# A change to a kernel

A Trainium2 kernel in Tile for eight cores. Each change is traced through the code before it is run; then its result is given, and at the end why.

## The inputs

From the reference program:

~~~python
D_MODEL = 2048
BATCH = 1
SEQ = 256
DEPTH = 1
MIX_W = D_MODEL // 2
DIFF_HEADS = 8
DIFF_HEAD_DIM = MIX_W // DIFF_HEADS // 2
DIFF_V_DIM = 2 * DIFF_HEAD_DIM
CONV_CH = MIX_W
CONV_WIDTH = 31
RET_HEADS = 8
RET_HEAD_DIM = MIX_W // RET_HEADS
N_BRANCH = 3
XATTN_HEADS = 4
XATTN_HEAD_DIM = D_MODEL // XATTN_HEADS
MEM_TOKENS = 256
FFN_HIDDEN = -(-8 * D_MODEL // (3 * 256)) * 256
ROPE_THETA = 10000.0
Q_BLOCK = 128
RET_CHUNK = 128
EPS = 1e-6
NEG_INF = -1e30
IN_SPLITS = [MIX_W, MIX_W, MIX_W,
             2 * CONV_CH,
             MIX_W, MIX_W, MIX_W, MIX_W,
             N_BRANCH * D_MODEL]
IN_COLS = sum(IN_SPLITS)
kernel_name = "hybrid_diffattn_conformer_retention_block"
_drawn_inputs = setup_float32
def setup_float32(seed: int = 0) -> dict:
    key = jax.random.key(0)
    ks = jax.random.split(key, 24)
    f32 = jnp.float32
    def nrm(k, shape, fan_in):
        return jax.random.normal(k, shape, f32) * fan_in ** -0.5
    def gain(k, shape):
        return 1.0 + 0.02 * jax.random.normal(k, shape, f32)
    return {
        "x": jax.random.normal(ks[0], (BATCH, SEQ, D_MODEL), f32),
        "mem": jax.random.normal(ks[1], (BATCH, MEM_TOKENS, D_MODEL), f32),
        "norm_mix": gain(ks[2], (DEPTH, D_MODEL)),
        "w_in": nrm(ks[3], (DEPTH, D_MODEL, IN_COLS), D_MODEL),
        "diff_lambda": 0.1 * jax.random.normal(ks[4], (DEPTH, 4, DIFF_HEAD_DIM), f32),
        "diff_subln": gain(ks[5], (DEPTH, DIFF_V_DIM)),
        "conv_w": nrm(ks[6], (DEPTH, CONV_WIDTH, CONV_CH), CONV_WIDTH),
        "conv_b": 0.02 * jax.random.normal(ks[7], (DEPTH, CONV_CH), f32),
        "conv_ln_g": gain(ks[8], (DEPTH, CONV_CH)),
        "conv_ln_b": 0.02 * jax.random.normal(ks[9], (DEPTH, CONV_CH), f32),
        "ret_gn_g": gain(ks[10], (DEPTH, MIX_W)),
        "w_branch": nrm(ks[11], (DEPTH, N_BRANCH, MIX_W, D_MODEL), MIX_W),
        "w_out": nrm(ks[12], (DEPTH, D_MODEL, D_MODEL), D_MODEL),
        "norm_xattn": gain(ks[13], (DEPTH, D_MODEL)),
        "norm_mem": gain(ks[14], (DEPTH, D_MODEL)),
        "xattn_wq": nrm(ks[15], (DEPTH, D_MODEL, D_MODEL), D_MODEL),
        "xattn_wkv": nrm(ks[16], (DEPTH, D_MODEL, 2 * D_MODEL), D_MODEL),
        "xattn_wo": nrm(ks[17], (DEPTH, D_MODEL, D_MODEL), D_MODEL),
        "norm_ffn": gain(ks[18], (DEPTH, D_MODEL)),
        "ffn_w13": nrm(ks[19], (DEPTH, D_MODEL, 2 * FFN_HIDDEN), D_MODEL),
        "ffn_w2": nrm(ks[20], (DEPTH, FFN_HIDDEN, D_MODEL), FFN_HIDDEN),
        "norm_final": gain(ks[21], (D_MODEL,)),
    }
def setup_float32(seed=0):
    import zlib
    import numpy as np
    out = dict(_drawn_inputs(seed))
    spreads = {}
    factors = {'norm_mix': 2.689,
     'diff_lambda': 8.0,
     'diff_subln': 5.912,
     'conv_b': 4.267,
     'conv_ln_g': 8.0,
     'conv_ln_b': 8.0,
     'ret_gn_g': 8.0,
     'norm_xattn': 8.0,
     'norm_mem': 8.0,
     'norm_ffn': 12.021,
     'norm_final': 7.615}
    for name, (base, spread) in spreads.items():
        noise = np.random.default_rng([zlib.crc32(name.encode()), seed]).standard_normal(out[name].shape)
        drawn = base * np.exp(spread * noise) if base else spread * noise
        out[name] = __import__('jax').numpy.asarray(drawn.astype(out[name].dtype))
    for name, factor in factors.items():
        out[name] = (out[name] * factor).astype(out[name].dtype)
    return out
def setup_inputs():
    return {k: jnp.asarray(v).astype(jnp.bfloat16) for k, v in setup_float32(0).items()}
~~~

## The kernel

This version passes the check below. Parts that the changes do not touch are left out, as marked.

~~~python
import math
import numpy as np
import ml_dtypes
import concourse.bass as bass
import concourse.tile as tile
from concourse import mybir
from concourse.replica_groups import get_cc_xor_peer_info
BF = mybir.dt.bfloat16
HF = mybir.dt.float16
F32 = mybir.dt.float32
ALU = mybir.AluOpType
ACTF = mybir.ActivationFunctionType
# ... lines 13 to 32 left out
def _tables():
    def bf(a):
        return np.asarray(a, np.float32).astype(ml_dtypes.bfloat16)
    ident = np.eye(128, dtype=np.float32)
# ... lines 37 to 54 left out
    packed = bf(np.concatenate([rot(32, 2), rot(64, 1), mask], 1))
# ... lines 56 to 64 left out
    return bf(ident), packed, trig, dec.reshape(1024, 256).astype(np.float16)
def kernel(tc, ins, outs):
# ... lines 67 to 70 left out
    trig_d = nc.inline_tensor(trign, name="c_trig")
    packed_d = nc.inline_tensor(packedn, name="c_packed")
    dec_d = nc.inline_tensor(decn, name="c_decay")
# ... lines 74 to 83 stand in the diff
        BIG = st.enter_context(tc.tile_pool(name="big", bufs=1))
        class P:
            @staticmethod
            def tile(shape, dtype, name):
                if name in OFF:
                    return BIG.tile(shape, dtype, name=name, offset=OFF[name])
                return P_.tile(shape, dtype, name=name)
        st.enter_context(tc.manual_schedule(engines={mybir.EngineType.PE, mybir.EngineType.Pool, mybir.EngineType.DVE, mybir.EngineType.Activation}))
        WK = st.enter_context(tc.tile_pool(name="wk", bufs=2))
        nhalf = P.tile([128, 4], F32, name="nhalf")
        nc.gpsimd.memset(nhalf[:], -0.5)
        def rsq(dst, src):
            nc.gpsimd.tensor_tensor(dst, src, nhalf[0:src.shape[0], 0:src.shape[1]], op=ALU.pow)
        PS = st.enter_context(tc.tile_pool(name="ps", bufs=1, space=bass.MemoryType.PSUM))
        def psA(shape, name, dtype=F32):
            return PS.tile(shape, dtype, name=name, tag="A", bufs=4)
        def psB(shape, name, dtype=F32):
            return PS.tile(shape, dtype, name=name, tag="B", bufs=2)
        def psC(shape, name, dtype=F32):
            return PS.tile(shape, dtype, name=name, tag="C", bufs=2)
        loads = []
        depth = [3]
        def load(dst, src, hold=None):
            d = nc.sync.dma_start(out=dst, in_=src)
            if hold is not None:
                tc.add_manual_dep(
                    d.ins, hold.ins.name,
                    mybir.DependencyInfo(mybir.DependencyClass.Sync, mybir.DependencyReason.DATA),
                    reason="exchange first",
                )
            if len(loads) >= depth[0]:
                tc.add_manual_dep(
                    d.ins, loads[-depth[0]].ins.name,
                    mybir.DependencyInfo(mybir.DependencyClass.Sync, mybir.DependencyReason.DATA),
                    reason="pace",
                )
            loads.append(d)
            return d
        xt = P.tile([128, 2, 2048], BF, name="xt")
        for t in range(2):
            load(xt[:, t, :], x[0, t * 128:(t + 1) * 128, :])
        ident = P.tile([128, 128], BF, name="ident")
        nc.scalar.dma_start(out=ident[:], in_=ident_d[:, :])
# ... lines 127 to 129 left out
        def colload(dst, col0, width, halves=2):
            ks = 16 // halves
            for hh in range(halves):
                load(
                    dst[:, hh * ks:(hh + 1) * ks, :],
# ... lines 135 to 142 stand in the diff
            colload(w_[:], 9216 + b * 2048, 256)
            wg.append(w_)
        sv = P.tile([32, 128], BF, name="sv")
        nc.sync.dma_start(out=sv[0:31, :], in_=ins["conv_w"][0, :, :])
        nc.sync.dma_start(out=sv[31:32, :], in_=ins["conv_b"][:, :])
# ... lines 148 to 157 stand in the diff
        nc.sync.dma_start(
# ... lines 159 to 171 stand in the diff
                self.ss = P.tile([128, 2], F32, name=f"{name}_ss")
                self.rc = P.tile([128, 2], F32, name=f"{name}_rc")
                self.s2 = P.tile([128, 2], F32, name=f"{name}_s2")
                self.junk = P.tile([128, 2048], BF, name=f"{name}_junk")
                self.out = P.tile([128, 2, 2048], HF, name=f"{name}n")
            def squares(self, t):
                src, junk = self.src, self.junk
                c = slice(t, t + 1)
                if t < self.dve_tiles:
                    nc.scalar.activation(junk[:, 0:1024], src[:, t, 0:1024], ACTF.Square, scale=2048 ** -0.5, accum_out=self.ss[:, c])
                    nc.vector.scalar_tensor_tensor(junk[:, 1024:2048], in0=src[:, t, 1024:2048], scalar=1.0 / 2048, in1=src[:, t, 1024:2048],
                                                   op0=ALU.mult, op1=ALU.mult, accum_out=self.s2[:, c])
                else:
                    nc.scalar.activation(junk[:], src[:, t, :], ACTF.Square, scale=2048 ** -0.5, accum_out=self.ss[:, c])
            def rstd(self, t):
                c = slice(t, t + 1)
                if t < self.dve_tiles:
                    nc.vector.tensor_scalar(self.rc[:, c], self.ss[:, c], self.s2[:, c], EPS, op0=ALU.add, op1=ALU.add)
                else:
                    nc.vector.tensor_scalar(self.rc[:, c], self.ss[:, c], EPS, None, op0=ALU.add)
                rsq(self.rc[:, c], self.rc[:, c])
            def scale(self, t):
# ... lines 194 to 211 left out
        wsrc = P.tile([128, 256], HF, name="wsrc")
# ... lines 213 to 218 left out
        warm(40, "warm0", wsrc)
        xnorm = Norm(xt, "x", 2)
        xn, rx = xnorm.out, xnorm.rc
        xnorm.squares(0)
        xnorm.rstd(0)
        xnorm.squares(1)
        xnorm.rstd(1)
        xnorm.scale(0)
        xnorm.scale(1)
        gcol = P.tile([128, 32], F32, name="gcol")
        pt = psC([128, 32], "pt_g", BF)
        nc.tensor.transpose(pt[:], gv[:], ident[0:32, 0:32])
        nc.vector.tensor_copy(gcol[:], pt[:])
        xT = P.tile([128, 16, 256], HF, name="xT")
        rms_T(xT, xn, 0, "x")
        for b in range(3):
            gload(b)
        def kload(dst, src, pieces=2):
            ks = 16 // pieces
            for hh in range(pieces):
# ... lines 239 to 245 stand in the diff
            load(memt[:, t, :], mem[0, t * 128:(t + 1) * 128, :])
        xs = P.tile([128, 2, 256], BF, name="xs")
        load(xs[:], x[0, :, bass.ds(pid * 256, 256)].rearrange("(t p) c -> p t c", p=128))
        wkv = P.tile([128, 16, 512], BF, name="wkv")
        def kvload(s_):
            for hh in range(2):
                load(wkv[:, hh * 8:hh * 8 + 8, s_ * 256:(s_ + 1) * 256],
                     ins["xattn_wkv"][0, hh * 1024:(hh + 1) * 1024, bass.ds(pid * 256 + s_ * 2048, 256)].rearrange("(k p) c -> p k c", p=128))
        depth[0] = 2
        kvload(0)
        wout = P.tile([128, 16, 256], BF, name="wout"); kload(wout[:], ins["w_out"][0, :, :])
        kvload(1)
        class Exchange:
            def __init__(self, outs, stream):
                self.ctx = tc.collective(replica_groups=GROUPS, shared_outs=outs, sems=len(outs), stream=stream)
                self.cc = self.ctx.__enter__()
            def gather(self, i, dst, src):
                inc = self.cc.remote_dma_broadcast_einops(dst, src, remote_sem=self.cc.sems[i], repeat="R p f -> S p R f")
                self.cc.wait_inc(self.cc.sems[i], inc, acquire=[dst])
            def swap(self, i, dst, mine):
                for arm in tc.SwitchCoreId([mybir.EngineType.Pool], n=128):
                    par = arm.logical % 2
                    peer = get_cc_xor_peer_info(arm.logical, 1)
# ... lines 269 to 359 stand in the diff
            for kb in range(t + 1):
                p = psB([128, 128], f"prs{t}{kb}")
                nc.tensor.matmul(p[:], lhsT=rkT[:, kb * 128:(kb + 1) * 128], rhs=rqT[:, t * 128:(t + 1) * 128], start=True, stop=True)
                s_ = WK.tile([128, 128], HF, name=f"rsc{t}{kb}", tag=f"rsc{kb}")
                d0 = 0 if kb == t else 128
                nc.vector.tensor_tensor(s_[:], p[:], dec[:, d0:d0 + 128], op=ALU.mult)
                sc.append(s_)
            return sc
# ... lines 368 to 374 stand in the diff
            nc.vector.bn_aggr(ba[:], bs[:])
            rs = WK.tile([128, 1], F32, name=f"rrs{t}", tag="rrs")
            nc.vector.tensor_scalar(rs[:], ba[:, 1:2], EPS, None, op0=ALU.add)
            rsq(rs[:], rs[:])
            return py, ba, rs
        def ret_norm(t, py, ba, rs):
            yn = WK.tile([128, 128], F32, name=f"ryn{t}", tag="ryn")
            nc.vector.tensor_scalar(yn[:], py[:], ba[:, 0:1], rs[:], op0=ALU.subtract, op1=ALU.mult)
            yb_ = WK.tile([128, 128], HF, name=f"ryb{t}", tag="ryb")
            nc.vector.scalar_tensor_tensor(yb_[:], in0=yn[:], scalar=0.5, in1=rgs[:, t, :], op0=ALU.mult, op1=ALU.mult)
            return yb_
        def ret_T(t, yb_):
# ... lines 387 to 393 stand in the diff
        pgate = {}
        def fill(n):
            for _ in range(n):
                b, c, hh = halves.pop(0)
                if hh == 0:
                    pgate[b, c] = psA([128, 256], f"pg{b}{c}")
                p = pgate[b, c]
                for k in range(hh * 8, hh * 8 + 8):
                    nc.tensor.matmul(p[:], lhsT=wg[b][:, k, c * 128:(c + 1) * 128], rhs=xT[:, k, :], start=k == 0, stop=k == 15)
                if hh == 1:
                    nc.scalar.activation(gth[:, b, c, :], p[:], ACTF.Tanh, scale=0.5)
        yaT = P.tile([128, 256], HF, name="yaT")
        def diff_scores(t):
            kw = (t + 1) * 128
            ps = [psB([128, 256], f"pds{t}{m}") for m in range(2)]
            for m, p in enumerate(ps):
# ... lines 410 to 422 left out
        def diff_weights(t, e, sm):
            nc.vector.reciprocal(sm[:], sm[:])
            dg = WK.tile([128, 2, 128], HF, name=f"ddg{t}", tag="ddg")
            nc.vector.tensor_scalar(dg[:, 0, :], ident16[:], sm[:, 0:1], None, op0=ALU.mult)
            nc.vector.tensor_scalar(dg[:, 1, :], ident16[:], sm[:, 1:2], nlam[:], op0=ALU.mult, op1=ALU.mult)
            return e, dg
        def diff_T(t, edg):
            e, dg = edg
            kw = (t + 1) * 128
            pT = psC([128, 256], f"pdwT{t}")
            for kb in range(t + 1):
                for m in range(2):
                    nc.tensor.matmul(pT[:, kb * 128:(kb + 1) * 128], lhsT=e[:, m, kb * 128:(kb + 1) * 128], rhs=dg[:, m, :], start=m == 0, stop=m == 1)
            wT = WK.tile([128, 256], HF, name=f"dwT{t}", tag="b", bufs=5)
            nc.vector.tensor_copy(wT[:, 0:kw], pT[:, 0:kw])
            return wT
# ... lines 439 to 445 stand in the diff
            nc.vector.tensor_scalar(s2[:], s2[:], 1.0 / 128, EPS, op0=ALU.mult, op1=ALU.add)
            rsq(s2[:], s2[:])
            return py, s2
        def diff_norm(t, py, s2):
            yn = WK.tile([128, 128], HF, name=f"dyn{t}", tag="dyn")
            nc.vector.tensor_scalar(yn[:], py[:], s2[:], None, op0=ALU.mult)
            return yn
        def diff_fin(t, yn):
            pT2 = psC([128, 128], f"pdyT{t}", HF)
            nc.tensor.transpose(pT2[:], yn[:], ident16[:])
            nc.scalar.activation(yaT[:, t * 128:(t + 1) * 128], pT2[:], ACTF.Copy, scale=sub8[:])
        def own_half(i):
            nc.vector.tensor_copy(PAIR[i][:, bass.ds(pid_dve % 2, 1)].rearrange("p r a b -> p (r a b)"),
# ... lines 459 to 464 left out
        def kv_v(t):
            p = psA([128, 256], f"pv{t}")
            for k in range(16):
                nc.tensor.matmul(p[:], lhsT=mT[:, k, t * 128:(t + 1) * 128], rhs=wkv[:, k, 256:512], start=k == 0, stop=k == 15)
            nc.scalar.copy(kvs[:, 2 + t, :], p[:])
        mparts, pbr = {}, {}
        def branch(t, b):
            ts_ = slice(t * 128, (t + 1) * 128)
            p = psA([128, 2, 128], f"pbr{t}{b}")
            for c in range(2):
                for R in range(8):
                    nc.tensor.matmul(p[:, c, :], lhsT=wb[:, b, R, c * 128:(c + 1) * 128], rhs=yall[:, b, R, ts_], start=R == 0, stop=R == 7)
            pbr[t, b] = p
        def finish(t, b):
            ts_ = slice(t * 128, (t + 1) * 128)
            p = pbr[t, b]
# ... lines 481 to 506 stand in the diff
        nc.vector.tensor_scalar_mul(sub8[:], scol[:, 35:36], 0.8)
        lp = P.tile([128, 2, 64], F32, name="lp")
        nc.vector.tensor_tensor(lp[:], dl[:, 0::2, :], dl[:, 1::2, :], op=ALU.mult)
        ls = P.tile([128, 2], F32, name="ls")
        nc.vector.tensor_reduce(ls[:], lp[:], axis=AX.X, op=ALU.add)
        le = P.tile([128, 2], F32, name="le")
# ... lines 513 to 518 stand in the diff
        cm2 = WK.tile([128, 2], F32, name="cm2")
        nc.vector.tensor_tensor(cm2[:], csm[:, 0:2], csm[:, 0:2], op=ALU.mult)
# ... lines 521 to 578 stand in the diff
        nc.vector.tensor_scalar_min(rcm[:], rx[:], 1.0)
        rc2 = P.tile([128, 2], F32, name="rc2")
        nc.vector.tensor_tensor(rc2[:], rcm[:], rcm[:], op=ALU.mult)
# ... lines 582 to 584 left out
        pb = psB([128, 256], "prxb")
        for t in range(2):
            nc.tensor.matmul(pb[:, t * 128:(t + 1) * 128], lhsT=rcm[:, t:t + 1].broadcast_to([128, 128]), rhs=identf[:], start=True, stop=True)
        grx = P.tile([128, 2, 256], F32, name="grx")
        for c in range(2):
            nc.vector.tensor_scalar(grx[:, c, :], pb[:], scol[:, 36 + c:37 + c], None, op0=ALU.mult)
        mnorm = Norm(memt, "m")
        fill(1)
# ... lines 593 to 605 stand in the diff
        for q4 in range(16):
            hh, s_, k0 = q4 // 8, q4 // 4 % 2, q4 % 4 * 4
            w13_parts.append((w13[:, k0:k0 + 4, s_ * HID + hh * 352:s_ * HID + (hh + 1) * 352],
                              ins["ffn_w13"][0, k0 * 128:(k0 + 4) * 128, bass.ds(pid * HID + s_ * 5632 + hh * 352, 352)]
                              .rearrange("(k p) c -> p k c", p=128)))
        def feed(n, hold=None):
            for _ in range(min(n, len(w13_parts))):
                load(*w13_parts.pop(0), hold=hold)
        PW = 264
        par_pe = pid_pe % 2
        def pack_pre(pay, val, gcols, name, factor=None):
            sq = WK.tile([128, 2, 128], BF, name=f"{name}_sq", tag="b", bufs=5)
            nc.scalar.activation(sq[:], val, ACTF.Square)
# ... lines 619 to 629 left out
        def wout_mm(t, mga, mid=None):
# ... lines 631 to 646 left out
        def q_mm(t, x1a):
# ... lines 648 to 659 left out
            sc = WK.tile([64, 1], F32, name=f"xsc{t}", tag="xsc")
# ... lines 661 to 679 left out
        def pT_(t, edg):
# ... lines 681 to 684 left out
            wT = WK.tile([128, 2, 64], HF, name=f"xwT{t}", tag="b", bufs=5)
# ... lines 686 to 696 left out
        def wo_mm(t, oa, x1, mid=None):
# ... lines 698 to 721 left out
        def ffn1(t, x2a, mid=None):
# ... lines 723 to 730 left out
            for hh in range(2):
# ... lines 732 to 740 left out
                th = P.tile([128, 352], F32, name=f"fth{t}{hh}")
# ... lines 742 to 759 left out
        def ffn2(t, aa, hi, lo, mid=None):
# ... lines 761 to 776 left out
            jk = WK.tile([128, 256], F32, name=f"fjk{t}", tag="f", bufs=8)
            nc.scalar.activation(jk[:], p[:], ACTF.Square, accum_out=pay[:, 256:258].bitcast(F32))
            final[0].gather(t, fa[t][:].bitcast(F32), pay[:].bitcast(F32))
            ss = WK.tile([128, 1], F32, name=f"gss{t}", tag="gss")
            nc.vector.tensor_reduce(ss[:], fa[t][:, :, 256:258].bitcast(F32).rearrange("p r o -> p (r o)"), axis=AX.X, op=ALU.add)
            nc.vector.tensor_scalar(ss[:], ss[:], 1.0 / 2048, EPS, op0=ALU.mult, op1=ALU.add)
            rsq(ss[:], ss[:])
            o = P.tile([128, 8, 256], BF, name=f"o{t}")
            for q4 in range(2):
                sl = slice(q4 * 4, q4 * 4 + 4)
                nc.vector.tensor_scalar(o[:, sl, :], fa[t][:, sl, 0:256], ss[:], None, op0=ALU.mult)
                nc.sync.dma_start(out=out[0, t * 128:(t + 1) * 128, q4 * 1024:(q4 + 1) * 1024],
                                  in_=o[:, sl, :].rearrange("p a b -> p (a b)"))
# ... lines 790 to 806 stand in the diff
        pr = psC([128, 2, 256], "pr", BF)
        for c in range(2):
            for t in range(2):
                nc.tensor.transpose(pr[:, c, t * 128:(t + 1) * 128], xs[:, t, c * 128:(c + 1) * 128], ident[:])
        nc.vector.tensor_copy(xres[:], pr[:])
        wq = P.tile([128, 16, 512], BF, name="wq"); kload(wq[:], ins["xattn_wq"][0, :, :], 4)
        wo = P.tile([128, 16, 256], BF, name="wo"); kload(wo[:], ins["xattn_wo"][0, :, :])
# ... lines 814 to 816 left out
        xm.close()
        x1s = [None, None]
        x1a = [P.tile([128, 8, PW], HF, name=f"x1a{t}") for t in range(2)]
# ... lines 820 to 863 left out
        gfin = P.tile([128, 256], BF, name="gfin")
        w2 = P.tile([128, 44, 256], BF, name="w2")
# ... lines 866 to 885 left out
~~~

## The check

Each version is built for the chip and then run in the instruction-level simulator with its race detector on. The run must end, and the outputs must be finite and agree with the reference within bounds. A version can fail by a data race, a semaphore race, a deadlock, NaN or inf, wrong values, a read of memory that it has not written, or a refusal by the build. The simulator fills memory that was never written with NaN and refuses most reads of bytes that still belong to an earlier tile. Tile gives a tile its slot at its first write; tiles of one tag take their slots in the order in which the code first writes them, while other ready work may be reordered; a deadlock over slots is found when the kernel is built.

## Change 1, to the kernel above

~~~diff
--- before.py
+++ after.py
@@ -74,10 +74,12 @@
     pid = nc.sync.partition_id()
     pid_pe = nc.tensor.partition_id()
     pid_dve = nc.vector.partition_id()
+    own_sp, pair_sp = pid % 2, pid // 2
+    own_pe, peer_pe = pid_pe % 2, (pid_pe + 1) % 2
     x = ins["x"]
     mem = ins["mem"]
     w_in = ins["w_in"]
-    OFF = {'wca': 0, 'wcb': 4096, 'wrq': 8192, 'wrk': 12288, 'wtk': 16384, 'wdq': 28672, 'wdk': 32768, 'wg0': 36864, 'wg1': 45056, 'wg2': 53248, 'w13': 0, 'aa0': 45056, 'wkv': 61440, 'wo': 45056, 'gfin': 69632, 'aT0': 73728, 'aT1': 75264, 'wb': 77824, 'aa1': 77824, 'xt': 90112, 'memt': 90112, 'x1a0': 90112, 'x1a1': 94336, 'diag': 98560, 'mT': 98560, 'oa0': 98560, 'oa1': 102656, 'xT': 106752, 'o0': 106752, 'o1': 110848, 'wq': 114944, 'wout': 131328, 'w2': 114944, 'both0': 137472, 'both1': 138496, 'x_junk': 139520, 'm_junk': 151808, 'yall': 139520, 'x2a0': 139520, 'x2a1': 143744, 'mga0': 151808, 'mga1': 156032, 'cst': 151808, 'csta': 153856, 'fa0': 151808, 'fa1': 156032, 'tabs': 160256, 'packed': 164352, 'x10': 164352, 'x11': 165376, 'mgd0': 166400, 'rgs': 167168, 'yc': 168192, 'u': 169216, 'rq_o': 169792, 'rk_o': 170304, 'dq_o': 170816, 'dk_o': 171328, 'x20': 167168, 'x21': 168192, 'x2h0': 169216, 'x2h1': 169728, 'x2l0': 170240, 'x2l1': 170752, 'oT0': 171264, 'x1p0': 57344, 'x1p1': 57888, 'x2p0': 58432, 'x2p1': 58976, 'fp0': 59520, 'fp1': 60064, 'fact0': 90112, 'fth00': 98560, 'fth01': 99968, 'fact1': 94336, 'fth10': 101376, 'fth11': 102784, 'cmu': 155904, 'xn': 114944, 'mn': 114944, 'kh': 160256, 'vh': 162304, 'wsrc': 151808}
+    OFF = {'wca': 0, 'wcb': 4096, 'wrq': 8192, 'wrk': 12288, 'wtk': 16384, 'wdq': 28672, 'wdk': 32768, 'wg0': 36864, 'wg1': 45056, 'wg2': 53248, 'w13': 0, 'aa0': 45056, 'wkv': 61440, 'wo': 45056, 'gfin': 69632, 'aT0': 73728, 'aT1': 75264, 'wb': 77824, 'aa1': 77824, 'xt': 90112, 'memt': 90112, 'x1a0': 90112, 'x1a1': 94336, 'diag': 98560, 'mT': 98560, 'oa0': 98560, 'oa1': 102656, 'xT': 106752, 'o0': 106752, 'o1': 110848, 'wq': 114944, 'wout': 131328, 'w2': 114944, 'both0': 137472, 'cabS': 143616, 'cabR': 144640, 'rqkS': 145664, 'rqkR': 146688, 'dqkS': 147712, 'dqkR': 148736, 'tkS': 149760, 'tkR': 162304, 'both1': 138496, 'x_junk': 139520, 'm_junk': 151808, 'yall': 139520, 'x2a0': 139520, 'x2a1': 143744, 'mga0': 151808, 'mga1': 156032, 'cst': 151808, 'csta': 153856, 'fa0': 151808, 'fa1': 156032, 'tabs': 160256, 'packed': 164352, 'x10': 164352, 'x11': 165376, 'mgd0': 166400, 'rgs': 167168, 'yc': 168192, 'u': 169216, 'rq_o': 169792, 'rk_o': 170304, 'dq_o': 170816, 'dk_o': 171328, 'x20': 167168, 'x21': 168192, 'x2h0': 169216, 'x2h1': 169728, 'x2l0': 170240, 'x2l1': 170752, 'oT0': 171264, 'x1p0': 57344, 'x1p1': 57888, 'x2p0': 58432, 'x2p1': 58976, 'fp0': 59520, 'fp1': 60064, 'fact0': 90112, 'fth00': 98560, 'fth01': 99968, 'fact1': 94336, 'fth10': 101376, 'fth11': 102784, 'cmu': 155904, 'xn': 114944, 'mn': 114944, 'kh': 160256, 'vh': 162304, 'wsrc': 151808}
     from contextlib import ExitStack
     with ExitStack() as st:
         P_ = st.enter_context(tc.tile_pool(name="main", bufs=1))
@@ -135,8 +137,10 @@
                     w_in[0, hh * ks * 128:(hh + 1) * ks * 128, bass.ds(pid * width + col0, width)]
                     .rearrange("(k p) c -> p k c", p=128),
                 )
-        wca = P.tile([128, 16, 128], BF, name="wca"); colload(wca[:], 3072, 128)
-        wcb = P.tile([128, 16, 128], BF, name="wcb"); colload(wcb[:], 4096, 128)
+        def halfload(dst, col0):
+            load(dst, w_in[0, bass.ds(own_sp * 1024, 1024), bass.ds(pair_sp * 256 + col0, 256)].rearrange("(k p) c -> p k c", p=128))
+        wca = P.tile([128, 8, 256], BF, name="wca"); halfload(wca[:], 3072)
+        wcb = P.tile([128, 8, 256], BF, name="wcb"); halfload(wcb[:], 4096)
         wg = []
         def gload(b):
             w_ = P.tile([128, 16, 256], BF, name=f"wg{b}")
@@ -148,10 +152,10 @@
         packed = P.tile([128, 384], BF, name="packed")
         nc.sync.dma_start(out=packed[:], in_=packed_d[:, :])
         rotd, rotr, mask = packed[:, 0:128], packed[:, 128:256], packed[:, 256:384]
-        wrq = P.tile([128, 16, 128], BF, name="wrq"); colload(wrq[:], 5120, 128)
+        wrq = P.tile([128, 8, 256], BF, name="wrq"); halfload(wrq[:], 5120)
         tabs = P.tile([128, 4, 256], HF, name="tabs")
         nc.sync.dma_start(out=tabs[:].rearrange("p a b -> p (a b)"), in_=trig_d[:, :])
-        wrk = P.tile([128, 16, 128], BF, name="wrk"); colload(wrk[:], 6144, 128)
+        wrk = P.tile([128, 8, 256], BF, name="wrk"); halfload(wrk[:], 6144)
         dec = P.tile([128, 256], HF, name="dec")
         nc.sync.dma_start(out=dec[:], in_=dec_d[bass.ds(pid * 128, 128), :])
         dl = P.tile([128, 4, 64], BF, name="dl")
@@ -159,13 +163,11 @@
             out=dl[:].rearrange("p a b -> p (a b)"),
             in_=ins["diff_lambda"][0, :, :].rearrange("a b -> (a b)").unsqueeze(0).broadcast_to([128, 256]),
         )
-        wtk = P.tile([128, 16, 384], BF, name="wtk")
-        for hh in range(2):
-            for i, col in enumerate((7168, 8192, 2048)):
-                load(wtk[:, hh * 8:hh * 8 + 8, i * 128:(i + 1) * 128],
-                     w_in[0, hh * 1024:(hh + 1) * 1024, bass.ds(pid * 128 + col, 128)].rearrange("(k p) c -> p k c", p=128))
-        wdq = P.tile([128, 16, 128], BF, name="wdq"); colload(wdq[:], 0, 128)
-        wdk = P.tile([128, 16, 128], BF, name="wdk"); colload(wdk[:], 1024, 128)
+        wtk = P.tile([128, 8, 3, 256], BF, name="wtk")
+        for i, col in enumerate((7168, 8192, 2048)):
+            halfload(wtk[:, :, i, :], col)
+        wdq = P.tile([128, 8, 256], BF, name="wdq"); halfload(wdq[:], 0)
+        wdk = P.tile([128, 8, 256], BF, name="wdk"); halfload(wdk[:], 1024)
         class Norm:
             def __init__(self, src, name, dve_tiles=0):
                 self.src, self.dve_tiles = src, dve_tiles
@@ -239,7 +241,7 @@
                 load(dst[:, hh * ks:(hh + 1) * ks, :],
                      src[hh * ks * 128:(hh + 1) * ks * 128, :].rearrange("(k p) c -> p k c", p=128))
         wb = P.tile([128, 3, 8, 256], BF, name="wb")
-        for b in (1, 2, 0):
+        for b in (2, 0, 1):
             load(wb[:, b], ins["w_branch"][0, b, :, :].rearrange("(k p) c -> p k c", p=128))
         memt = P.tile([128, 2, 2048], BF, name="memt")
         for t in range(2):
@@ -269,91 +271,98 @@
                     self.cc.remote_dma(dst[:, par], mine, remote_sem=self.cc.sems[i], pid=peer.peer_pid,
                                        routing_id=peer.peer_routing_id, dma_engine_mask=peer.peer_dma_mask)
                     self.cc.wait_inc(self.cc.sems[i], bin(peer.peer_dma_mask).count("1"), acquire=[dst[:, 1 - par]])
+            def pair(self, i, dst, mine):
+                for arm in tc.SwitchCoreId([mybir.EngineType.Pool], n=128):
+                    peer = get_cc_xor_peer_info(arm.logical, 1)
+                    self.cc.remote_dma(dst, mine, remote_sem=self.cc.sems[i], pid=peer.peer_pid,
+                                       routing_id=peer.peer_routing_id, dma_engine_mask=peer.peer_dma_mask)
+                    self.cc.wait_inc(self.cc.sems[i], bin(peer.peer_dma_mask).count("1"), acquire=[dst])
             def close(self):
                 self.ctx.__exit__(None, None, None)
-        def projT(w_, c0, name, mid=None):
+        def xk(k):
+            return xT[:, bass.ds(own_pe * 8 + k, 1), :].rearrange("p o f -> p (o f)")
+        def half_mm(w_, who, name):
             p = psA([128, 256], name)
-            for k in range(16):
-                if k == 8 and mid:
-                    mid()
-                nc.tensor.matmul(p[:], lhsT=w_[:, k, c0:c0 + 128], rhs=xT[:, k, :], start=k == 0, stop=k == 15)
+            for k in range(8):
+                nc.tensor.matmul(p[:], lhsT=w_[:, k, bass.ds(who * 128, 128)], rhs=xk(k), start=k == 0, stop=k == 7)
             return p
-        def rope_raw(p, name, scale=1.0):
+        def give(i, ws, name):
+            S = P.tile([128, 2, 256], HF, name=f"{name}S")
+            for c, w_ in enumerate(ws):
+                p = half_mm(w_, peer_pe, f"p{name}{c}g")
+                nc.scalar.copy(S[:, c, :], p[:])
+            px.pair(i, recv[name][:].rearrange("p a b -> p (a b)"), S[:].rearrange("p a b -> p (a b)"))
+        def keep(ws, name):
+            return [half_mm(w_, own_pe, f"p{name}{c}k") for c, w_ in enumerate(ws)]
+        def rope_raw(p, other, name):
             raw = WK.tile([128, 256], HF, name=f"{name}_raw", tag="b", bufs=5)
-            nc.scalar.activation(raw[:], p[:], ACTF.Copy, scale=scale)
+            nc.vector.tensor_tensor(raw[:], p[:], other, op=ALU.add)
             return raw
-        def rope_fin(p, raw, rotm, ti, name, scale=None):
+        def rope_fin(raw, rotm, ti, name, scale=1.0):
             pr_ = psC([128, 256], f"{name}_rot")
             nc.tensor.matmul(pr_[:], lhsT=rotm, rhs=raw[:], start=True, stop=True)
             t1 = WK.tile([128, 256], F32, name=f"{name}_t1", tag="f", bufs=8)
-            if scale is None:
-                nc.vector.tensor_tensor(t1[:], p[:], tabs[:, ti, :], op=ALU.mult)
-            else:
-                nc.vector.scalar_tensor_tensor(t1[:], in0=p[:], scalar=scale, in1=tabs[:, ti, :], op0=ALU.mult, op1=ALU.mult)
+            nc.vector.scalar_tensor_tensor(t1[:], in0=raw[:], scalar=scale, in1=tabs[:, ti, :], op0=ALU.mult, op1=ALU.mult)
             t2 = WK.tile([128, 256], F32, name=f"{name}_t2", tag="f", bufs=8)
-            nc.vector.tensor_tensor(t2[:], pr_[:], tabs[:, ti + 1, :], op=ALU.mult)
+            nc.vector.scalar_tensor_tensor(t2[:], in0=pr_[:], scalar=scale, in1=tabs[:, ti + 1, :], op0=ALU.mult, op1=ALU.mult)
             o = P.tile([128, 256], HF, name=f"{name}_o")
             nc.vector.tensor_tensor(o[:], t1[:], t2[:], op=ALU.add)
             return o
-        pca = projT(wca, 0, "pca")
-        can = WK.tile([128, 256], F32, name="can", tag="f", bufs=8)
-        nc.scalar.activation(can[:], pca[:], ACTF.Copy, scale=0.5)
-        pcb = projT(wcb, 0, "pcb")
-        cth = WK.tile([128, 256], F32, name="cth", tag="f", bufs=8)
-        nc.scalar.activation(cth[:], pcb[:], ACTF.Tanh, scale=0.5)
-        u = P.tile([128, 286], HF, name="u")
-        nc.vector.memset(u[:, 0:30], 0.0)
-        nc.vector.scalar_tensor_tensor(u[:, 30:286], in0=cth[:], scalar=1.0, in1=can[:], op0=ALU.add, op1=ALU.mult)
+        recv = {n: P.tile([128, 2, w], HF, name=f"{n}R") for n, w in (("cab", 256), ("rqk", 256), ("tk", 384), ("dqk", 256))}
+        cst = P.tile([128, 4], F32, name="cst")
+        csta = P.tile([128, 8, 4], F32, name="csta")
+        px = Exchange([recv["cab"][:], recv["rqk"][:], recv["tk"][:], recv["dqk"][:], csta[:]], "p")
         identf = P.tile([128, 128], F32, name="identf")
         nc.gpsimd.tensor_copy(identf[:], ident[:])
         ones = P.tile([128, 128], BF, name="ones")
         nc.gpsimd.memset(ones[:], 1.0)
-        prq = projT(wrq, 0, "prq")
-        rqraw = rope_raw(prq, "rq")
+        u = P.tile([128, 286], HF, name="u")
+        nc.vector.memset(u[:, 0:30], 0.0)
+        give(0, (wca, wcb), "cab")
         scol = P.tile([128, 40], F32, name="scol")
         pt2 = psC([128, 32], "pt_s", BF)
         nc.tensor.transpose(pt2[:], sv[:], ident[0:32, 0:32])
         nc.vector.tensor_copy(scol[:, 0:32], pt2[:])
         diag = P.tile([128, 31, 128], BF, name="diag")
         for k in range(31):
-            eng = nc.gpsimd if k % 4 == 0 else nc.vector
-            eng.tensor_scalar(diag[:, k, :], ident[:], scol[:, k:k + 1], None, op0=ALU.mult)
+            nc.vector.tensor_scalar(diag[:, k, :], ident[:], scol[:, k:k + 1], 0.5, op0=ALU.mult, op1=ALU.mult)
         sw = P.tile([8, 128], BF, name="sw")
         for r0, src in enumerate(("conv_ln_g", "conv_ln_b", "ret_gn_g", "diff_subln")):
             nc.scalar.dma_start(out=sw[r0:r0 + 1, :], in_=ins[src][:, :])
         nc.scalar.dma_start(out=sw[4:6, :], in_=ins["norm_xattn"][0, :].rearrange("(k p) -> k p", p=128))
         nc.scalar.dma_start(out=sw[6:8, :], in_=ins["norm_ffn"][0, :].rearrange("(k p) -> k p", p=128))
-        prk = projT(wrk, 0, "prk")
-        rkraw = rope_raw(prk, "rk")
-        rqT = rope_fin(prq, rqraw, rotr, 2, "rq")
-        pconv = psB([128, 256], "pconv")
-        for k in range(31):
-            nc.tensor.matmul(pconv[:], lhsT=diag[:, k, :], rhs=u[:, k:k + 256], start=k == 0, stop=k == 30)
-        yc = P.tile([128, 256], F32, name="yc")
-        nc.vector.tensor_scalar(yc[:], pconv[:], scol[:, 31:32], None, op0=ALU.add)
-        ycb = WK.tile([128, 2, 256], HF, name="ycb", bufs=1)
-        nc.scalar.activation(ycb[:, 0, :], pconv[:], ACTF.Identity, bias=scol[:, 31:32])
-        nc.scalar.activation(ycb[:, 1, :], pconv[:], ACTF.Square, bias=scol[:, 31:32])
-        rkT = rope_fin(prk, rkraw, rotr, 2, "rk")
-        pt3 = psC([128, 8], "pt_w", BF)
-        nc.tensor.transpose(pt3[:], sw[:], ident[0:8, 0:8])
-        nc.vector.tensor_copy(scol[:, 32:40], pt3[:])
-        rv = P.tile([128, 2, 128], HF, name="rv")
-        dv = P.tile([128, 2, 128], HF, name="dv")
+        pca, pcb = keep((wca, wcb), "cab")
+        give(1, (wrq, wrk), "rqk")
+        cb = WK.tile([128, 256], F32, name="cb", tag="f", bufs=8)
+        nc.vector.tensor_tensor(cb[:], pcb[:], recv["cab"][:, 1, :], op=ALU.add)
+        ca = WK.tile([128, 256], F32, name="ca", tag="f", bufs=8)
+        nc.vector.tensor_tensor(ca[:], pca[:], recv["cab"][:, 0, :], op=ALU.add)
+        cth = WK.tile([128, 256], F32, name="cth", tag="f", bufs=8)
+        nc.scalar.activation(cth[:], cb[:], ACTF.Tanh, scale=0.5)
+        nc.vector.scalar_tensor_tensor(u[:, 30:286], in0=cth[:], scalar=1.0, in1=ca[:], op0=ALU.add, op1=ALU.mult)
+        prq, prk = keep((wrq, wrk), "rqk")
+        tks = P.tile([128, 2, 384], HF, name="tks")
         rgs = P.tile([128, 2, 128], F32, name="rgs")
-        ptk = []
-        def tk_mm(t, hh):
-            if hh == 0:
-                ptk.append(psA([128, 384], f"ptk{t}"))
-            for k in range(hh * 8, hh * 8 + 8):
-                nc.tensor.matmul(ptk[t][:], lhsT=xT[:, k, t * 128:(t + 1) * 128], rhs=wtk[:, k, :], start=k == 0, stop=k == 15)
-        def tk_fin(t):
-            p = ptk[t]
-            nc.vector.tensor_copy(rv[:, t, :], p[:, 0:128])
-            nc.scalar.copy(dv[:, t, :], p[:, 256:384])
+        def tk_mm(t, who, name):
+            p = psA([128, 3, 128], name)
+            for k in range(8):
+                nc.tensor.matmul(p[:], lhsT=xk(k)[:, t * 128:(t + 1) * 128], rhs=wtk[:, k, :, bass.ds(who * 128, 128)], start=k == 0, stop=k == 7)
+            return p[:].rearrange("p a b -> p (a b)")
+        def tk_fin(t, p):
+            nc.vector.tensor_tensor(tks[:, t, :], p, recv["tk"][:, t, :], op=ALU.add)
             th = WK.tile([128, 128], F32, name=f"rgth{t}", tag="rgth")
-            nc.scalar.activation(th[:], p[:, 128:256], ACTF.Tanh, scale=0.5)
-            nc.vector.scalar_tensor_tensor(rgs[:, t, :], in0=th[:], scalar=1.0, in1=p[:, 128:256], op0=ALU.add, op1=ALU.mult)
+            nc.scalar.activation(th[:], tks[:, t, 128:256], ACTF.Tanh, scale=0.5)
+            nc.vector.scalar_tensor_tensor(rgs[:, t, :], in0=th[:], scalar=1.0, in1=tks[:, t, 128:256], op0=ALU.add, op1=ALU.mult)
+        tkS = P.tile([128, 2, 384], HF, name="tkS")
+        for t in range(2):
+            nc.scalar.copy(tkS[:, t, :], tk_mm(t, peer_pe, f"ptk{t}g"))
+        px.pair(2, recv["tk"][:].rearrange("p a b -> p (a b)"), tkS[:].rearrange("p a b -> p (a b)"))
+        rqraw = rope_raw(prq, recv["rqk"][:, 0, :], "rq")
+        rkraw = rope_raw(prk, recv["rqk"][:, 1, :], "rk")
+        ptk = [tk_mm(0, own_pe, "ptk0k")]
+        rqT = rope_fin(rqraw, rotr, 2, "rq")
+        rkT = rope_fin(rkraw, rotr, 2, "rk")
+        ptk.append(tk_mm(1, own_pe, "ptk1k"))
         yrT = P.tile([128, 256], HF, name="yrT")
         def ret_scores(t):
             sc = []
@@ -368,7 +377,7 @@
         def ret_out(t, sc):
             py = psB([128, 128], f"pry{t}")
             for kb in range(t + 1):
-                nc.tensor.matmul(py[:], lhsT=sc[kb][:], rhs=rv[:, kb, :], start=kb == 0, stop=kb == t)
+                nc.tensor.matmul(py[:], lhsT=sc[kb][:], rhs=tks[:, kb, 0:128], start=kb == 0, stop=kb == t)
             bs = WK.tile([128, 6], F32, name=f"rbs{t}", tag="rbs")
             nc.vector.bn_stats(bs[:], py[:])
             ba = WK.tile([128, 2], F32, name=f"rba{t}", tag="rba")
@@ -387,7 +396,6 @@
             pT = psC([128, 128], f"pryT{t}", HF)
             nc.tensor.transpose(pT[:], yb_[:], ident16[:])
             nc.scalar.activation(yrT[:, t * 128:(t + 1) * 128], pT[:], ACTF.Copy, scale=scol[:, 34:35])
-        yall = P.tile([128, 3, 8, 256], HF, name="yall")
         kvs = P.tile([128, 4, 256], HF, name="kvs")
         gth = P.tile([128, 3, 2, 256], HF, name="gth")
         halves = [(b, c, hh) for b in range(3) for c in range(2) for hh in range(2)]
@@ -439,7 +447,7 @@
         def diff_out(t, wT):
             py = psA([128, 128], f"pdy{t}")
             for kb in range(t + 1):
-                nc.tensor.matmul(py[:], lhsT=wT[:, kb * 128:(kb + 1) * 128], rhs=dv[:, kb, :], start=kb == 0, stop=kb == t)
+                nc.tensor.matmul(py[:], lhsT=wT[:, kb * 128:(kb + 1) * 128], rhs=tks[:, kb, 256:384], start=kb == 0, stop=kb == t)
             jk = WK.tile([128, 128], F32, name=f"djk{t}", tag="djk")
             s2 = WK.tile([128, 1], F32, name=f"ds2{t}", tag="ds2")
             nc.scalar.activation(jk[:], py[:], ACTF.Square, accum_out=s2[:])
@@ -481,26 +489,23 @@
             m = WK.tile([128, 2, 128], F32, name=f"mg{t}{b}", tag="f", bufs=8)
             nc.vector.scalar_tensor_tensor(m[:], in0=gth[:, b, :, ts_], scalar=1.0, in1=p[:], op0=ALU.add, op1=ALU.mult)
             mparts[t, b] = m
-            if b == 2:
-                nc.vector.tensor_tensor(m[:], m[:], mparts[t, 1][:], op=ALU.add)
+            if b == 0:
+                nc.vector.tensor_tensor(m[:], m[:], mparts[t, 2][:], op=ALU.add)
         def merge(t):
             mg = P.tile([128, 2, 128], HF, name=f"mgd{t}")
-            nc.vector.tensor_tensor(mg[:], mparts[t, 2][:], mparts[t, 0][:], op=ALU.add)
+            nc.vector.tensor_tensor(mg[:], mparts[t, 0][:], mparts[t, 1][:], op=ALU.add)
             xm.gather(t, mga[t][:], mg[:].rearrange("p a b -> p (a b)"))
-        tk_mm(0, 0)
-        pst = psB([128, 4], "pst")
-        for i in range(4):
-            nc.tensor.matmul(pst[:, i:i + 1], lhsT=ycb[:, i // 2, (i % 2) * 128:(i % 2 + 1) * 128], rhs=ones[:, 0:1], start=True, stop=True)
-        cst = P.tile([128, 4], F32, name="cst")
-        nc.vector.tensor_copy(cst[:], pst[:])
-        csta = P.tile([128, 8, 4], F32, name="csta")
-        xc = Exchange([csta[:]], "c")
-        xc.gather(0, csta[:], cst[:])
-        xc.close()
-        xy = Exchange([yall[:, 0], yall[:, 1], yall[:, 2]], "y")
-        tk_mm(1, 0)
+        give(3, (wdq, wdk), "dqk")
         rsc0 = ret_scores(0)
         rsc1 = ret_scores(1)
+        tk_fin(0, ptk[0])
+        tk_fin(1, ptk[1])
+        pdq, pdk = keep((wdq, wdk), "dqk")
+        ro0 = ret_out(0, rsc0)
+        ro1 = ret_out(1, rsc1)
+        pt3 = psC([128, 8], "pt_w", BF)
+        nc.tensor.transpose(pt3[:], sw[:], ident[0:8, 0:8])
+        nc.vector.tensor_copy(scol[:, 32:40], pt3[:])
         lnh = P.tile([128, 2], F32, name="lnh")
         nc.vector.tensor_scalar_mul(lnh[:], scol[:, 32:34], 0.5)
         sub8 = P.tile([128, 1], F32, name="sub8")
@@ -513,6 +518,45 @@
         nc.scalar.activation(le[:], ls[:], ACTF.Exp)
         nlam = P.tile([128, 1], F32, name="nlam")
         nc.vector.scalar_tensor_tensor(nlam[:], in0=le[:, 1:2], scalar=-0.2, in1=le[:, 0:1], op0=ALU.add, op1=ALU.subtract)
+        ryb0 = ret_norm(0, *ro0)
+        ryb1 = ret_norm(1, *ro1)
+        pconv = psB([128, 256], "pconv")
+        def conv_mm(taps):
+            for k in taps:
+                nc.tensor.matmul(pconv[:], lhsT=diag[:, k, :], rhs=u[:, k:k + 256], start=k == 0, stop=k == 30)
+        conv_mm(range(14))
+        dqraw = rope_raw(pdq, recv["dqk"][:, 0, :], "dq")
+        dkraw = rope_raw(pdk, recv["dqk"][:, 1, :], "dk")
+        dqT = rope_fin(dqraw, rotd, 0, "dq", 0.125)
+        dkT = rope_fin(dkraw, rotd, 0, "dk")
+        ret_T(0, ryb0)
+        ret_T(1, ryb1)
+        conv_mm(range(14, 31))
+        yc = P.tile([128, 256], F32, name="yc")
+        nc.vector.tensor_scalar(yc[:], pconv[:], scol[:, 31:32], None, op0=ALU.add)
+        ycb = WK.tile([128, 2, 256], HF, name="ycb", bufs=1)
+        nc.scalar.activation(ycb[:, 0, :], pconv[:], ACTF.Identity, bias=scol[:, 31:32])
+        nc.scalar.activation(ycb[:, 1, :], pconv[:], ACTF.Square, bias=scol[:, 31:32])
+        d0 = diff_scores(0)
+        fill(1)
+        pst = psC([128, 4], "pst")
+        for i in range(4):
+            nc.tensor.matmul(pst[:, i:i + 1], lhsT=ycb[:, i // 2, (i % 2) * 128:(i % 2 + 1) * 128], rhs=ones[:, 0:1], start=True, stop=True)
+        nc.vector.tensor_copy(cst[:], pst[:])
+        px.gather(4, csta[:], cst[:])
+        px.close()
+        yall = P.tile([128, 3, 8, 256], HF, name="yall")
+        xy = Exchange([yall[:, 0], yall[:, 1], yall[:, 2]], "y")
+        xy.gather(2, yall[:, 2], yrT[:])
+        fill(1)
+        dw0 = diff_weights(0, *d0)
+        wT0 = diff_T(0, dw0)
+        d1 = diff_scores(1)
+        dw1 = diff_weights(1, *d1)
+        do0 = diff_out(0, wT0)
+        fill(2)
+        wT1 = diff_T(1, dw1)
+        yn0 = diff_norm(0, *do0)
         csm = WK.tile([128, 4], F32, name="csm")
         nc.vector.tensor_reduce(csm[:], csta[:].rearrange("p r f -> p f r"), axis=AX.X, op=ALU.add)
         nc.vector.tensor_scalar(csm[:], csm[:], 1.0 / 1024, None, op0=ALU.mult)
@@ -521,58 +565,28 @@
         nc.vector.tensor_tensor(csm[:, 2:4], csm[:, 2:4], cm2[:], op=ALU.subtract)
         nc.vector.tensor_scalar(csm[:, 2:4], csm[:, 2:4], 0.0, EPS, op0=ALU.max, op1=ALU.add)
         rsq(csm[:, 2:4], csm[:, 2:4])
-        tk_mm(0, 1)
-        tk_fin(0)
-        tk_mm(1, 1)
+        fill(1)
+        do1 = diff_out(1, wT1)
+        diff_fin(0, yn0)
+        fill(2)
+        yn1 = diff_norm(1, *do1)
         pcs = psB([128, 512], "pcs")
         for i in range(4):
             nc.tensor.matmul(pcs[:, i * 128:(i + 1) * 128], lhsT=csm[:, i:i + 1].broadcast_to([128, 128]), rhs=identf[:], start=True, stop=True)
         cmu = P.tile([128, 2, 256], F32, name="cmu")
         nc.scalar.copy(cmu[:].rearrange("p a b -> p (a b)"), pcs[:])
-        tk_fin(1)
-        dqh = []
-        pdq = projT(wdq, 0, "pdq")
-        dqraw = rope_raw(pdq, "dq", 0.125)
-        ro0 = ret_out(0, rsc0)
-        ro1 = ret_out(1, rsc1)
-        pdk = projT(wdk, 0, "pdk", lambda: dqh.append(rope_fin(pdq, dqraw, rotd, 0, "dq", 0.125)))
-        dqT = dqh[0]
-        ryb0 = ret_norm(0, *ro0)
-        ryb1 = ret_norm(1, *ro1)
-        dkraw = rope_raw(pdk, "dk")
-        fill(1)
-        dkT = rope_fin(pdk, dkraw, rotd, 0, "dk")
-        ret_T(0, ryb0)
-        ret_T(1, ryb1)
-        xy.gather(2, yall[:, 2], yrT[:])
-        fill(1)
-        d0 = diff_scores(0)
-        fill(2)
-        dw0 = diff_weights(0, *d0)
+        diff_fin(1, yn1)
         ycn = WK.tile([128, 256], F32, name="ycn", tag="f", bufs=8)
         nc.vector.tensor_tensor(ycn[:], yc[:], cmu[:, 0, :], op=ALU.subtract)
         nc.vector.tensor_tensor(ycn[:], ycn[:], cmu[:, 1, :], op=ALU.mult)
-        wT0 = diff_T(0, dw0)
-        d1 = diff_scores(1)
         zh = WK.tile([128, 256], F32, name="zh", tag="f", bufs=8)
         nc.vector.tensor_scalar(zh[:], ycn[:], lnh[:, 0:1], lnh[:, 1:2], op0=ALU.mult, op1=ALU.add)
         zth = WK.tile([128, 256], F32, name="zth", tag="f", bufs=8)
         nc.scalar.activation(zth[:], zh[:], ACTF.Tanh)
-        dw1 = diff_weights(1, *d1)
-        do0 = diff_out(0, wT0)
-        fill(2)
         ybT = P.tile([128, 256], HF, name="ybT")
         nc.vector.scalar_tensor_tensor(ybT[:], in0=zth[:], scalar=1.0, in1=zh[:], op0=ALU.add, op1=ALU.mult)
+        xy.gather(0, yall[:, 0], yaT[:])
         xy.gather(1, yall[:, 1], ybT[:])
-        wT1 = diff_T(1, dw1)
-        yn0 = diff_norm(0, *do0)
-        fill(1)
-        do1 = diff_out(1, wT1)
-        diff_fin(0, yn0)
-        fill(2)
-        yn1 = diff_norm(1, *do1)
-        diff_fin(1, yn1)
-        xy.gather(0, yall[:, 0], yaT[:])
         sel = P.tile([128, 64], F32, name="sel")
         nc.vector.tensor_copy(sel[:], identf[:, bass.ds((pid_dve % 2) * 64, 64)])
         rcm = P.tile([128, 2], F32, name="rcm")
@@ -593,13 +607,15 @@
         mnorm.squares(0)
         fill(2)
         mnorm.squares(1)
+        branch(0, 2)
+        finish(0, 2)
+        branch(1, 2)
+        finish(1, 2)
+        branch(0, 0)
+        finish(0, 0)
         branch(0, 1)
+        mnorm.rstd(0)
         finish(0, 1)
-        branch(1, 1)
-        finish(1, 1)
-        branch(0, 2)
-        mnorm.rstd(0)
-        finish(0, 2)
         xy.close()
         w13 = P.tile([128, 16, 2 * HID], BF, name="w13")
         w13_parts = []
@@ -790,17 +806,15 @@
         mga = [P.tile([128, 8, 256], HF, name=f"mga{t}") for t in range(2)]
         PAIR = [P.tile([128, 2, 2, 256], HF, name=n) for n in ("kh", "vh")]
         xm = Exchange([mga[0][:], mga[1][:], PAIR[0][:]], "m")
-        branch(0, 0)
+        merge(0)
         mnorm.scale(0)
-        finish(0, 0)
-        merge(0)
-        branch(1, 2)
+        branch(1, 0)
         mnorm.rstd(1)
-        finish(1, 2)
+        finish(1, 0)
+        branch(1, 1)
+        finish(1, 1)
+        merge(1)
         mnorm.scale(1)
-        branch(1, 0)
-        finish(1, 0)
-        merge(1)
         mT = P.tile([128, 16, 256], HF, name="mT")
         rms_T(mT, mnorm.out, 16, "m")
         xres = P.tile([128, 2, 256], F32, name="xres")
~~~

### Trace

1. The diff, hunk by hunk.
 - Header: adds `own_sp, pair_sp` and `own_pe, peer_pe`, and new `OFF` entries cabS to tkS (143616 to 151296) and tkR (162304).
 - Loads: `wca`, `wcb`, `wrq`, `wrk`, `wdq`, `wdk` become [128,8,256] and `wtk` becomes [128,8,3,256], through `halfload`; the `wb` order becomes (2,0,1).
 - Exchange: adds `pair`. `projT` gives way to `half_mm`, `give` and `keep` (PSUM tag A); `rope_raw` and `rope_fin` are rewritten (tags b, f, C).
 - Convolution: 0.5 moves from `can` into `diag`; the matmuls move later as `conv_mm`.
 - Token projections: `rv` and `dv` become `tks`; `tk_mm` and `tk_fin` are rewritten.
 - `yall` is created later; exchange "c" is folded into "p" with five semaphores.
 - `finish` and `merge` order: 2, 0, 1.
 - Middle schedule: ret, diff, conv statistics and `fill` calls are reordered; `pst` moves to tag C.
 - Tail: `branch`/`finish` calls are reordered around `xy.close()` and `xm`.

2. Addresses. `x_junk` is 2048*2 = 4096 B, so 139520 to 143616, exactly where cabS starts. Each 2*256*2 = 1024 B buffer abuts the next up to 149760, and tkS (1536 B) ends at 151296. tkR is 162304 to 163840; `tabs` ends at 162304 and `packed` starts at 164352. The overlaps left are `yall` (139520 to 151808) and `vh`. `yall = P.tile(...)` follows `px.close()`, and the last receive read there is `dkraw`, which is earlier in the code. `vh` comes long after `tk_fin`. These close. The weights keep their byte sizes: 8*256 = 16*128, and 8*3*256 = 16*384.

3. Does the split contraction add up? Core pid loads rows own*1024 onward and columns (pid//2)*256 onward. Its own columns pid*128 equal pair*256 + own*128, so `keep` with `who = own_pe` picks its own half and `give` with `peer_pe` picks the other core's. `xk(k)` reads xT block own*8+k: for pid 3, k=0 this is block 8, whose rows 1024 onward match the load; k=7 is block 15. The local sum plus `recv` covers all 16 blocks. Closed.

4. Scales. `ca` is now twice the old `can`, so `u` doubles, and `diag` gets `0.5` as its second scalar, exact in bf16. For dq the raw tile is unscaled, and both t1 and t2 apply 0.125; formerly raw carried it for t2. Equal. In `finish`, b==0 adds `mparts[t, 2]`, and `merge` adds parts 0 and 1. For t=0 the calls are 2, 0, 1, then `merge(0)`; for t=1 the same. Closed.

5. Semaphores. `pair` uses `sems[i]`, i = 0 to 3, one receive buffer each, with the popcount that `swap` uses; `gather(4)` uses the fifth. Each core sends before it waits, in the same Pool order on all cores: pair 0, 1, 2, 3, gather 4, then xy. Could a core wait for a send behind its own wait? The send is printed before `wait_inc` in each arm, so no cycle appears.

6. PSUM slots. Tag A allocations run cab give 2, cab keep 2, rqk give 2, rqk keep 2, tk give 2, tk keep 2, dqk give 2, dqk keep 2. The fifth needs the first's ACT copy, earlier on ACT. The rqk keep pair can take the slots freed by the rqk give copies. ptk0k needs one of the tk give copies or `rqraw`; both precede. For tag B, `pry0` and `pry1` are both live until `ret_norm`, which precedes `conv_mm`; `pconv` then stays beside only one other tile until `yc` and `ycb`, which are issued before `diff_scores(0)`. A bank per tile keeps `pconv`'s interrupted group from meeting another group's first matmul: the Trainium skill's PSUM page makes that clear of bits per bank and quadrant. No cycle found.

7. New operands. The DVE adds read one PSUM tile and one SBUF tile, so the Trainium skill's limit of one PSUM tensor input for VectorE holds. The tk output is 3*128*4 = 1536 B, within a 2 KiB bank. GpSimd gets no PSUM operand. Closed.

8. The `fill` calls moved, so the halves are counted. `halves` has 3*2*2 = 12 entries, and `fill` pops one per trip with no guard. Only the trip with `hh == 1` runs `nc.scalar.activation(gth[:, b, c, :], p[:], ACTF.Tanh, scale=0.5)`.
 - Before, removed calls: 1 (after `dkraw`), 1 (after `xy.gather(2`), 2 (after `d0`), 2 (after `do0`), 1 (after `yn0`), 2 (after `diff_fin(0, yn0)`) = 9. Kept calls: `fill(1)` after `mnorm = Norm(memt, "m")` and `fill(2)` between the squares = 3. Total 12.
 - After, added calls: 1 (after `d0`), 1 (after `xy.gather(2`), 2 (after `do0`), 1 (after the csm `rsq`), 2 (after `diff_fin(0, yn0)`) = 7. Kept: 3. Total 10.

9. Could left-out lines supply the missing two? They are the same in both versions. In the passing code the printed calls already empty the list; one more trip would raise on `halves.pop(0)`. So no hidden `fill` call with a nonzero count exists, and no printed line in the new tail calls `fill`.

10. The pops by hand: trips 1 and 2 give (0,0); 3 and 4 (0,1); 5 opens (1,0); 6 completes it; 7 opens (1,1); 8, the call after `mnorm`, completes it; 9 and 10 are (2,0). The entries (2,1,0) and (2,1,1) stay in the list. So `pg21` is never formed and `gth[:, 2, 1, :]` is never written; the only printed writer of `gth` is that activation.

11. Who reads it? The first new tail call is `branch(0, 2)` then `finish(0, 2)`, whose line is `nc.vector.scalar_tensor_tensor(m[:], in0=gth[:, b, :, ts_], scalar=1.0, in1=p[:], ...)`. With b=2 and t=0 it reads c=0 and c=1, columns 0 to 127. The c=1 part, 128 fp16 per partition, has no producer; `finish(1, 2)` reads the other 128. Tile can order a read only after a write that exists. On every core and schedule DVE therefore reads unwritten bytes there; if let through, NaN would flow into `m`, `mgd0` and the output.

12. Remaining places. `tks` replaces `rv` (columns 0:128, from 7168) and `dv` (256:384, from 2048), with the gate at 128:256 from 8192; the order in the `wtk` loop agrees. `px.gather(4, ...)` comes after the `cst` copy and before the `csm` reduce. `scol` 32:40 is filled by pt3 before `lnh` and before `ret_T`. No second fault appears.

13. Weighing: the exchange and its slots trace through, but the gate projection for branch 2, second column half, has been lost with two `fill` trips. The fault is certain and is first met at `finish(0, 2)`. It is forecast as a read of memory never written; NaN in the output would be its consequence.

Verdict before the run: it reads memory that it has not written, or goes out of bounds (chance of passing: 3 in 100).

### Result

The version read memory that it had not written, or went out of bounds.

~~~text
concourse.bass_interp.WorkerFailure: Worker process crashed during simulation: 1 (exit code 1), 3 (exit code 1), 4 (exit code 1), 5 (exit code 1), 6 (exit code 1)
Worker 1 raised RuntimeError: Attempt to read data for sbuf tensor gth_1265 (id: 69) accessed memory that's partially uninitialized
(The other workers' errors are in this exception's `raised`, and on stderr.)
~~~

## Trying a fix

Steps 8 to 11 of the trace found this fault. Worker 1's `gth_1265` is the `gth` whose part `[:, 2, 1, :]` stays unwritten after 10 trips against 12 entries. With `halves` in its present order, a repair must supply two trips before `finish(0, 2)`; after `diff_fin(1, yn1)` the list is still in order.

~~~diff
--- before.py
+++ after.py
@@ -577,4 +577,5 @@
         nc.scalar.copy(cmu[:].rearrange("p a b -> p (a b)"), pcs[:])
         diff_fin(1, yn1)
+        fill(2)
         ycn = WK.tile([128, 256], F32, name="ycn", tag="f", bufs=8)
         nc.vector.tensor_tensor(ycn[:], yc[:], cmu[:, 0, :], op=ALU.subtract)
~~~

The trips become 12, so trips 11 and 12 form `pg21` and its Tanh precedes `finish(0, 2)`. At the new place `pg11` is completed and `pg20` opened; `pdy0`, `pdy1` and the earlier gate tiles have readers printed above, so the four slots of tag A suffice. No bytes are added to SBUF. The remaining risk is a second fault in the pair exchange or its buffer overlaps that the crash hid; none was found, which leaves passing likely. Chance of passing: 77 in 100.

The patched version passed the check.

The patched version passed, so 12 trips are enough and the count in the cause is borne out for the build and the simulator; it was not run on a chip. The patch cures the fault, adds no order that the 12 entries did not need, and gives up no part of the change. Widening the kept `fill(2)` between the squares to `fill(4)` would also supply the trips, but no run tested that.

## Why change 1 failed

The deciding rule, that each element needs a writer before its reader, comes from the code and the message. Before the change, trips equal in number to the entries of `halves` protected `gth`. That `finish(0, 2)` is the reading instruction is likely, since the message does not name it. A chip would be harmed too: the code adds 1 to whatever bytes lie there and multiplies by `p`.

The trace in hindsight. The forecast before the run of change 1 was right, and steps 8 to 11 decided it.

Step 2 is false where it says that `yall` and `vh` are the overlaps left: `OFF` also puts `x2a1` at 143744, which is inside `cabS`, and `x2a0` at 139520, which starts in front of `cabS` and reaches 128 bytes into it if it fills the 4224 bytes up to `x2a1`. The lines that create and write these two tiles are left out.

Step 5 gives a wrong reason. By default `wait_inc` executes nothing and holds no engine, so its place after the send in an arm is not what rules out a cycle here; later accesses to `dst`, such as the DVE adds, wait for the count.

Step 6 is incomplete: its closing "No cycle found" rests on tag A up to the dqk keep pair and on tag B up to `diff_scores(0)`; tag C and the later tiles were not counted there.

Step 9 rested partly on left-out lines, inferred from the passing version emptying the list. The patched version's total of 12 supports that inference: with a hidden trip besides, `halves.pop(0)` would have raised. Its pass also bears out the conclusions of steps 2, 5 and 6 for the build and the simulator, not for a chip.

To carry over. When a change reschedules calls that drain a fixed work list, add up the trips before and after against the list's length, and find which outputs the leftover entries would have written.
